# A change to a kernel

A Trainium2 kernel in Tile for eight cores. Each change is traced through the code before it is run; then its result is given, and at the end why.

## The inputs

From the reference program:

~~~python
D_MODEL = 2048
BATCH = 1
SEQ = 256
DEPTH = 1
GRID_W = 64
HEAD_DIM = 128
NA_HEADS = 4
NA_WIN_R = 8
NA_WIN_C = 16
DA_HEADS = 4
DA_QK_DIM = 64
DA_V_DIM = 2 * DA_QK_DIM
DA_BLOCK = 128
GDN_HEADS = 8
GDN_DK = 128
GDN_DV = 128
GDN_CONV = 5
GDN_CHUNK = 64
N_BRANCHES = 3
FFN_HIDDEN = (((8 * D_MODEL + 2) // 3 + 255) // 256) * 256
RMS_EPS = 1e-6
NA_W = NA_HEADS * HEAD_DIM
DA_QK_W = DA_HEADS * 2 * DA_QK_DIM
DA_V_W = DA_HEADS * DA_V_DIM
GDN_K_W = GDN_HEADS * GDN_DK
GDN_V_W = GDN_HEADS * GDN_DV
GDN_CONV_CH = 2 * GDN_K_W + GDN_V_W
IN_SIZES = (NA_W, NA_W, NA_W, DA_QK_W, DA_QK_W, DA_V_W, GDN_K_W, GDN_K_W, GDN_V_W, GDN_V_W, 2 * GDN_HEADS, 2 * GDN_HEADS)
IN_WIDTH = sum(IN_SIZES)
kernel_name = "hybrid_natten_diffattn_gdn_block"
~~~

The reference program's inputs, by name, type and shape, before any split over the cores:

~~~text
x: bfloat16 [1, 256, 2048]
c: bfloat16 [1, 2048]
ada_w: bfloat16 [1, 2048, 12288]
ada_b: bfloat16 [1, 12288]
norm1_g: bfloat16 [1, 2048]
norm2_g: bfloat16 [1, 2048]
w_in: bfloat16 [1, 2048, 7200]
gate_w: bfloat16 [1, 2048, 6144]
gate_b: bfloat16 [1, 6144]
na_qnorm_g: bfloat16 [1, 128]
na_knorm_g: bfloat16 [1, 128]
na_rpb: bfloat16 [1, 4, 15, 31]
da_qnorm_g: bfloat16 [1, 64]
da_knorm_g: bfloat16 [1, 64]
da_lambda: bfloat16 [1, 4, 64]
da_subln_g: bfloat16 [1, 128]
gdn_conv_w: bfloat16 [1, 5, 3072]
gdn_a_log: bfloat16 [1, 2, 8]
gdn_dt_bias: bfloat16 [1, 2, 8]
gdn_norm_g: bfloat16 [1, 128]
w_branch_a: bfloat16 [1, 512, 2048]
w_branch_b: bfloat16 [1, 512, 2048]
w_branch_c: bfloat16 [1, 1024, 2048]
w_out: bfloat16 [1, 2048, 2048]
ffn_w1: bfloat16 [1, 2048, 5632]
ffn_w3: bfloat16 [1, 2048, 5632]
ffn_w2: bfloat16 [1, 5632, 2048]
~~~

## The kernel

This version passes the check below. Parts that the changes do not touch are left out, as marked.

~~~python
import math
import numpy as np
import ml_dtypes
from concourse import bass, mybir
BF = mybir.dt.bfloat16
F32 = mybir.dt.float32
A = mybir.AluOpType
F = mybir.ActivationFunctionType
RG = [list(range(8))]
ALL = ("core_a", "core_b", "hbm")
EPS = 1e-6
def input_shard_spec():
    return {k: (None, None, ALL) for k in ("w_branch_a", "w_branch_b", "w_branch_c", "w_out", "ffn_w1", "ffn_w3", "ffn_w2")}
def _consts():
    bf = ml_dtypes.bfloat16
    p = np.arange(128)
    i = np.arange(256)
    ident = np.eye(128)
    up = (p[:, None] <= p[None]).astype(float)
    lf = []
    for l in range(6):
        b = 1 << l
        r, c = p[:, None], p[None]
        lf.append(((r // (2 * b) == c // (2 * b)) & ((r // b) % 2 == 1) & ((c // b) % 2 == 0)).astype(float))
    half = lambda m: np.concatenate([m[:64, :64], m[64:, 64:]], axis=0)
# ... lines 26 to 30 left out
    for r in range(8):
# ... lines 32 to 34 left out
        if na:
            typ[r, :, 2] = 128 ** -0.5
            typ[r, :, 4] = 1.0
            mty[r] = 1.0 / 128
        else:
            typ[r, :64, 2] = 0.125
            typ[r, 64:, 3] = 0.125
# ... lines 42 to 44 left out
        for t in range(2):
            q = t * 128 + p
            if na:
                qc, kc = q % 64, i % 64
                st = np.clip(qc - 8, 0, 48)
                ok = (kc[None] >= st[:, None]) & (kc[None] < st[:, None] + 16)
                amask[r, :, t] = np.where(ok, 0.0, -1e9)
            else:
                amask[r, :, t] = -(2.0 ** (-2.0 * (r - 3))) * np.abs(q[:, None] - i[None])
    return ident.astype(bf), cst, typ, mty.astype(bf), amask.reshape(8, 128, 512).astype(bf)
class Plan:
    def __init__(self, pe):
        self.pe = pe
        self.now = 0.0
        self.chains = []
        self.fill = []
        self.done = {}
    def matmul(self, out, lhsT, rhs, **kw):
        n = 1
        for d in rhs.shape[1:]:
            n *= d
        self.now += max(n / 1950.0, 0.03)
        if kw.get("tile_position"):
            self.now += 0.01
        return self.pe.matmul(out, lhsT, rhs, **kw)
    def transpose(self, out, in_, identity):
        self.now += 0.07
        return self.pe.transpose(out, in_, identity)
    def spawn(self, gen, prio, after=0.0):
        self.chains.append([prio, len(self.chains), self.now + after, gen])
        self.chains.sort(key=lambda c: c[:2])
    def fin(self, name, after=0.0):
        self.done[name] = self.now + after
    def until(self, *names):
        while any(n not in self.done for n in names):
            yield 0.05
        t = max(self.done[n] for n in names) - self.now
        if t > 0:
            yield t
    def run(self):
        while self.chains or self.fill:
            c = next((c for c in self.chains if c[2] <= self.now + 1e-6), None)
            if c is not None:
                try:
                    c[2] = next(c[3]) + self.now
                except StopIteration:
                    self.chains.remove(c)
                continue
            if self.fill and self.fill[0][0] <= self.now + 1e-6:
                try:
                    next(self.fill[0][1])
                except StopIteration:
                    self.fill.pop(0)
                continue
            self.now = min([c[2] for c in self.chains] + [f[0] for f in self.fill[:1]])
def kernel(tc, ins, outs):
    nc = tc.nc
    idn_n, cst_n, typ_n, mty_n, amask_n = _consts()
    cons = dict(idn=nc.inline_tensor(idn_n, name="c_idn"), cst=nc.inline_tensor(cst_n, name="c_cst"),
                typ=nc.inline_tensor(typ_n, name="c_typ"), mty=nc.inline_tensor(mty_n, name="c_mty"),
                amask=nc.inline_tensor(amask_n, name="c_amask"))
    pids = (nc.sync.partition_id(), nc.scalar.partition_id(), nc.gpsimd.partition_id(), nc.vector.partition_id())
    with tc.sbuf_pool(name="keep", bufs=1) as K, tc.sbuf_pool(name="wts", bufs=1) as W, \
            tc.psum_pool(name="ps", bufs=8) as P:
        g = {}
        def kt(name, shape, dt=BF):
            g[name] = K.tile(shape, dt, name=name)
            return g[name]
        hT = kt("hT", [128, 16, 256])
        kt("modS", [128, 4], F32)
        kt("modG", [128, 8, 4], F32)
        kt("w4s", [128, 2, 32])
        kt("w4", [128, 8, 2, 32])
        kt("yaS", [128, 256])
        kt("yaG", [128, 8, 256])
        kt("ycS", [128, 256])
        kt("ycG", [128, 8, 256])
        g["mgS"] = [K.tile([128, 256], BF, name=f"mgS{c}") for c in range(2)]
        g["mgG"] = [K.tile([128, 8, 256], BF, name=f"mgG{c}") for c in range(2)]
        g["x2G"] = [K.tile([128, 8, 257], BF, name=f"x2G{c}") for c in range(2)]
        kt("ssS", [1, 256], F32)
        kt("ssG", [8, 256], F32)
        hv = [hT[:, 8 * c:8 * c + 8, :] for c in range(2)]
        g["gG"] = [t[:] for t in g["mgG"]] + [g["yaG"][:], g["ycG"][:]] + hv
        g["fG"] = [t[:].rearrange("p r c -> p (r c)")[:, 0:2048].rearrange("p (r c) -> p r c", r=8) for t in g["x2G"]]
        shared = [t[:] for t in [g["modG"], g["w4"], g["yaG"], g["ycG"]] + g["mgG"] + g["x2G"] + [g["ssG"], hT]]
        with tc.collective(replica_groups=RG, shared_outs=shared, sems=18) as cc:
            sems = list(cc.sems)
            def gather(dst, src, pat="R p c -> S p R c", **kw):
                s = sems.pop(0)
                inc = cc.remote_dma_broadcast_einops(dst, src, remote_sem=s, repeat=pat, **kw)
                cc.wait_inc(s, inc, acquire=[dst])
            E_ = mybir.EngineType
            with tc.manual_schedule(engines={E_.PE, E_.Activation, E_.SP, E_.Pool}):
                late = _body(tc, ins, outs, nc, K, W, P, gather, pids, cons, g)
            with tc.manual_schedule(engines={E_.PE, E_.Activation, E_.SP, E_.Pool, E_.DVE}):
                late()
def _body(tc, ins, outs, nc, K, W, P, gather, pids, cons, g):
    V, S, G, T, SP = nc.vector, nc.scalar, nc.gpsimd, nc.tensor, nc.sync
    pid, pida, pidg, pidv = pids
    hT = g["hT"]
    kt_view = lambda ap: ap.rearrange("(k p) c -> p k c", p=128)
    ds = lambda r, mul, base, n: bass.ds(r * mul + base, n)
    X = mybir.AxisListType.X
    def ps(shape, dt=F32):
        return P.tile(shape, dt, name="ps", tag="ps")
    def w8(name):
        return W.tile([128, 4608], BF, name=name, tag="w8", bufs=6)
    def wtile():
        return W.tile([128, 2816], BF, name="win", tag="win", bufs=8)
    idn = K.tile([128, 128], BF, name="idn")
    ident = idn[:]
    tri = K.tile([128, 2, 384], BF, name="tri")
    cst = K.tile([128, 896], BF, name="cst")
    TF = [tri[:, 0, 128:384], tri[:, 0, 0:256]]
    TB = [tri[:, 1, 128:384], tri[:, 1, 0:256]]
    LM = [cst[:, l * 128:l * 128 + 128] for l in range(6)]
    flip = cst[:, 768:896]
    vc = K.tile([16, 128], BF, name="vc")
    va = K.tile([32, 128], BF, name="va")
    vb = K.tile([8, 128], BF, name="vb")
    v2 = K.tile([16, 256], BF, name="v2")
    typ = K.tile([128, 8], F32, name="typ")
    mty = K.tile([128, 128], BF, name="mty")
    amask = K.tile([128, 2, 256], BF, name="amask")
    rpbt = K.tile([128, 2, 4, 64], BF, name="rpbt")
    lamt = K.tile([128, 2, 2, 64], BF, name="lamt")
    alog = K.tile([128, 2], BF, name="alog")
    dtb = K.tile([128, 2], BF, name="dtb")
    xo = K.tile([128, 2, 256], BF, name="xo")
    epsT = K.tile([128, 1], F32, name="epsT")
    scr = K.tile([1, 4], F32, name="scr")
    V.memset(epsT[:], EPS)
    V.memset(tri[:], 0.0)
    V.memset(tri[:, 0, 256:384], 1.0)
    V.memset(tri[:, 1, 0:128], 1.0)
    for t_ in (va, vb, v2):
        V.memset(t_[:], 0.0)
    S.dma_start(out=ident, in_=cons["idn"][:, :])
    S.dma_start(out=vc[:], in_=ins["c"][0].rearrange("(a b) -> a b", a=16))
    S.dma_start(out=v2[0:6, :], in_=ins["ada_b"][0].rearrange("(s c) -> s c", s=6)[:, ds(pida, 256, 0, 256)])
    S.dma_start(out=va[0:16, :], in_=ins["norm1_g"][0].rearrange("(a b) -> a b", a=16))
    S.preload_act_table_set("natural_log_exp_and_others")
    win = ins["w_in"][0]
    w4s, w4 = g["w4s"], g["w4"]
    G.dma_start(out=w4s[:], in_=win[ds(pidg, 256, 0, 256), 7168:7200].rearrange("(k p) c -> p k c", p=128))
    for s_ in range(3):
        G.dma_start(out=va[16 + 5 * s_:21 + 5 * s_, :], in_=ins["gdn_conv_w"][0][:, ds(pidg, 128, 1024 * s_, 128)])
    G.dma_start(out=alog[:], in_=ins["gdn_a_log"][0][:, ds(pidg, 1, 0, 1)].rearrange("a b -> (a b)").partition_broadcast(128))
    G.dma_start(out=dtb[:], in_=ins["gdn_dt_bias"][0][:, ds(pidg, 1, 0, 1)].rearrange("a b -> (a b)").partition_broadcast(128))
    G.dma_start(out=v2[6:9, :], in_=ins["gate_b"][0].rearrange("(s c) -> s c", s=3)[:, ds(pidg, 256, 0, 256)])
    G.dma_start(out=v2[9:10, :], in_=ins["norm2_g"][0:1, ds(pidg, 256, 0, 256)])
    gather(w4[:], w4s[:], "R p k c -> S p R k c")
    def late_smalls():
        G.dma_start(out=typ[:], in_=cons["typ"][ds(pidg, 1, 0, 1), :, :].rearrange("a p c -> p (a c)"))
        G.dma_start(out=lamt[:], in_=ins["da_lambda"][0].rearrange("(a b) c -> a b c", a=2).partition_broadcast(128))
        G.dma_start(out=vb[0:1, :], in_=ins["gdn_norm_g"][0:1, :])
        G.dma_start(out=vb[1:2, :], in_=ins["na_qnorm_g"][0:1, :])
        G.dma_start(out=vb[2:3, :], in_=ins["na_knorm_g"][0:1, :])
        for h_ in range(2):
            G.dma_start(out=vb[3:4, 64 * h_:64 * h_ + 64], in_=ins["da_qnorm_g"][0:1, :])
            G.dma_start(out=vb[4:5, 64 * h_:64 * h_ + 64], in_=ins["da_knorm_g"][0:1, :])
        G.dma_start(out=vb[5:6, :], in_=ins["da_subln_g"][0:1, :])
        G.dma_start(out=mty[:], in_=cons["mty"][ds(pidg, 1, 0, 1), :, :].rearrange("a p c -> p (a c)"))
        G.dma_start(out=amask[:].rearrange("p a b -> p (a b)"), in_=cons["amask"][ds(pidg, 1, 0, 1), :, :].rearrange("a p c -> p (a c)"))
        for qr in range(4):
            src = bass.AP(ins["na_rpb"], (pidg % 4) * 465 + (7 - qr) * 31 - 48, [[1, 64], [31, 4], [1, 64]])
            G.dma_start(out=rpbt[64 * (qr % 2):64 * (qr % 2) + 64, qr // 2, :, :], in_=src)
    flight = []
    sync_dep = mybir.DependencyInfo(mybir.DependencyClass.Sync, mybir.DependencyReason.DATA)
    def ld(out, in_):
        i_ = SP.dma_start(out=out, in_=in_)
        if len(flight) >= 6:
            tc.add_manual_dep(i_.ins, flight[-6].ins.name, sync_dep, reason="bounds the loads in flight")
        flight.append(i_)
    ada = kt_view(ins["ada_w"][0])
    gk = kt_view(ins["gate_w"][0])
    wk = kt_view(win)
    P3 = ((0, 3), (3, 6), (6, 9), (9, 12), (12, 16))
    P2 = tuple((a, a + 2) for a in range(0, 16, 2))
    PM = ((0, 3), (3, 6), (6, 9), (9, 12), (12, 14), (14, 16))
    def load_cols(name, src, pieces=P3):
        t = w8(name)
        v = t[:, 0:4096].rearrange("p (k c) -> p k c", k=16)
        for a, b in pieces:
            ld(v[:, a:b, :], src(a, b))
        return v
    load_ada = lambda sec, pieces=P3: load_cols(f"ada{sec}", lambda a, b: ada[:, a:b, ds(pid, 256, 2048 * sec, 256)], pieces)
    load_gate = lambda br, pieces=P3: load_cols(f"gate{br}", lambda a, b: gk[:, a:b, ds(pid, 256, 2048 * br, 256)], pieces)
    def load_win(colf, pieces=P3):
        v = wtile()[:, 0:2048].rearrange("p (k c) -> p k c", k=16)
        for a, b in pieces:
            ld(v[:, a:b, :], wk[:, a:b, bass.ds(colf, 128)])
        return v
    xin = ins["x"][0].rearrange("(t p) c -> p t c", p=128)
    x = [wtile()[:, 0:2048] for _ in range(2)]
    for t_ in range(2):
        for a in range(0, 2048, 1024):
            ld(x[t_][:, a:a + 1024], xin[:, t_, a:a + 1024])
    ada_sh1 = load_ada(0)
    ada_sc1 = load_ada(1)
    acol = lambda off: pid * 128 + (pid // 4) * 1024 + off
    w_g = [load_gate(0, P2)]
    w_k = load_win(pid * 128 + 4096)
    def w2at(r_, j):
        s_, n = divmod(r_, 3)
        return w2t[s_][:, 5 * n + j, :] if j < 5 else w2t[2][:, 10 + r_, :]
    def sig3(dst, tmp):
        S.activation(tmp, tmp, F.Exp, scale=-1.0)
        S.activation(tmp, tmp, F.Ln, bias=1.0)
        S.activation(dst, tmp, F.Exp, scale=-1.0)
    cT = ps([128, 16], BF)
    T.transpose(cT[:], vc[:], ident[0:16, 0:16])
    cc_ = K.tile([128, 16], F32, name="cc_")
    V.tensor_scalar(cc_[:], cT[:], -40.0, None, A.max)
    csg = K.tile([128, 16], F32, name="csg")
    cx = K.tile([128, 16], F32, name="cx")
    V.tensor_copy(cx[:], cc_[:])
    sig3(csg[:], cx[:])
    csil = K.tile([128, 16], BF, name="csil")
    V.tensor_tensor(csil[:], csg[:], cc_[:], A.mult)
    ssx = K.tile([128, 4], F32, name="ssx")
    rsx = K.tile([128, 2], F32, name="rsx")
    junk = hT[:].rearrange("p (t k) c -> p t (k c)", t=2)
    S.activation(junk[:, 0, :], x[0], F.Square, accum_out=ssx[:, 0:1])
    V.scalar_tensor_tensor(junk[:, 1, 0:1024], x[1][:, 0:1024], 1.0, x[1][:, 0:1024], A.mult, A.mult, accum_out=ssx[:, 1:2])
    S.activation(rsx[:, 0:1], ssx[:, 0:1], F.Ln, bias=epsT[:], scale=1.0 / 2048)
    S.activation(rsx[:, 0:1], rsx[:, 0:1], F.Exp, scale=-0.5)
    S.activation(junk[:, 1, 1024:2048], x[1][:, 1024:2048], F.Square, accum_out=ssx[:, 2:3])
    V.tensor_tensor(ssx[:, 3:4], ssx[:, 1:2], ssx[:, 2:3], A.add)
    S.activation(rsx[:, 1:2], ssx[:, 3:4], F.Ln, bias=epsT[:], scale=1.0 / 2048)
    S.activation(rsx[:, 1:2], rsx[:, 1:2], F.Exp, scale=-0.5)
    dg = [K.tile([128, 128], BF, name=f"dg{t_}") for t_ in range(2)]
    for t_ in range(2):
        V.tensor_scalar(dg[t_][:], ident, rsx[:, t_:t_ + 1], None, A.mult)
    def xtrans(t_):
        for k4 in range(4):
            pt = ps([128, 4, 128])
            for j in range(4):
                T.matmul(pt[:, j, :], x[t_][:, (4 * k4 + j) * 128:(4 * k4 + j + 1) * 128], dg[t_][:], start=True, stop=True)
            (S.copy if k4 % 2 else V.tensor_copy)(hT[:, 4 * k4:4 * k4 + 4, 128 * t_:128 * t_ + 128], pt[:])
    for t_ in range(2):
        V.tensor_copy(xo[:, t_, :], x[t_][:, ds(pidv, 256, 0, 256)])
    xtrans(0)
    xtrans(1)
    v2T = ps([128, 2, 16], BF)
    for j in range(2):
        T.transpose(v2T[:, j, :], v2[:, 128 * j:128 * j + 128], ident[0:16, 0:16])
    vv2 = K.tile([128, 2, 16], F32, name="vv2")
    V.tensor_copy(vv2[:], v2T[:])
    vaT = ps([128, 32], BF)
    T.transpose(vaT[:], va[:], ident[0:32, 0:32])
    vva = K.tile([128, 32], F32, name="vva")
    V.tensor_copy(vva[:], vaT[:])
    def ada_cols(wts, out_ps, o0):
        for j in range(2):
            for k in range(16):
                T.matmul(out_ps[:, o0 + j:o0 + j + 1], wts[:, k, 128 * j:128 * j + 128], csil[:, k:k + 1], start=k == 0, stop=k == 15)
    modS, modG = g["modS"], g["modG"]
    for n, wt in enumerate((ada_sh1, ada_sc1)):
        mp = [ps([128, 1]) for _ in range(2)]
        for k in range(16):
            for j in range(2):
                T.matmul(mp[j][:], wt[:, k, 128 * j:128 * j + 128], csil[:, k:k + 1], start=k == 0, stop=k == 15)
        for j in range(2):
            V.tensor_tensor(modS[:, 2 * n + j:2 * n + j + 1], mp[j][:], vv2[:, j, n:n + 1], A.add)
    SP.dma_start(out=scr[:], in_=modS[0:1, :])
    warm = ps([128, 512])
    for _ in range(8):
        T.matmul(warm[:], ident, x[0][:, 0:512], start=True, stop=True)
    gather(modG[:], modS[:])
    w_q = load_win(pid * 128 + 3072)
    ld(tri[:, :, 128:256], cons["cst"][:, 0:256].rearrange("p (a c) -> p a c", a=2))
    w_aq = load_win(acol(0))
    ld(cst[:], cons["cst"][:, 256:1152])
    w_ak = load_win(acol(512))
    w_v = load_win(pid * 128 + 5120)
    w_av = load_win(acol(1024))
    w_z = load_win(pid * 128 + 6144)
    w_g.append(load_gate(1))
    w_g.append(load_gate(2))
    t = w8("wbr")
    w_br = t[:, 0:4096].rearrange("p (k c) -> p k c", k=16)
    for wi, n, o in (("w_branch_a", 4, 0), ("w_branch_b", 4, 4), ("w_branch_c", 8, 8)):
        for h_ in range(0, n, 2):
            ld(w_br[:, o + h_:o + h_ + 2, :], kt_view(ins[wi][0])[:, h_:h_ + 2, :])
    ada_gt1 = load_ada(2, PM)
    w_o = load_cols("wout", lambda a, b: kt_view(ins["w_out"][0])[:, a:b, :], PM)
    w1v, w3v = kt_view(ins["ffn_w1"][0]), kt_view(ins["ffn_w3"][0])
    w13 = {}
    w13t = {}
    def load_w13(ks, lo, hi):
        for k in ks:
            if k not in w13t:
                w13t[k] = wtile()[:].rearrange("p (a w c) -> p a w c", a=2, w=2)
            v = w13t[k]
            for w_, src in enumerate((w1v, w3v)):
                ld(v[:, :, w_, lo:hi], src[:, k:k + 3:2, lo:hi])
            for a in range(2):
                w13[k + 2 * a] = v[:, a]
# ... lines 345 to 347 left out
    scb = K.tile([1, 8], BF, name="scb")
    def loads_after(t_):
        SP.dma_start(out=scb[:], in_=t_[0:1, 0:8])
    def loads_mid():
        loads_after(g["mgS"][1])
        load_w13((8, 12, 1, 5), 0, 384)
    w2 = ins["ffn_w2"][0].rearrange("(r h) c -> r h c", r=8)
    w2t = []
    def loads_end(t_):
        loads_after(t_)
        load_w13((9, 13), 0, 384)
        load_w13((0, 4, 8, 12, 1, 5, 9, 13), 384, 704)
        for s_, rs in enumerate(((0, 1, 2), (3, 4, 5), (6, 7))):
            t = w8(f"w2_{s_}")
            v = t[:].rearrange("p (k c) -> p k c", c=256)
            for n, r_ in enumerate(rs):
                for a, b in ((0, 3), (3, 5)):
                    ld(v[:, 5 * n + a:5 * n + b, :], w2[r_, 128 * a:128 * b, :].rearrange("(j p) c -> p j c", p=128))
            if s_ == 2:
                for q_ in range(4):
                    ld(v[:, 10 + q_, :], w2[:, 640 + 16 * q_:656 + 16 * q_, :])
            w2t.append(v)
        return load_ada(5, PM)
    late_smalls()
    g1s = K.tile([128, 8, 2], F32, name="g1s")
    V.scalar_tensor_tensor(g1s[:], modG[:, :, 2:4], 1.0, vva[:, 0:16].rearrange("p (a b) -> p a b", b=2), A.add, A.mult)
    for k in range(16):
        sc_, sh_ = g1s[:, k // 2, k % 2:k % 2 + 1], modG[:, k // 2, k % 2:k % 2 + 1]
        if k % 3 == 2:
            S.activation(hT[:, k, :], hT[:, k, :], F.Identity, bias=sh_, scale=sc_)
        else:
            V.tensor_scalar(hT[:, k, :], hT[:, k, :], sc_, sh_, A.mult, A.add)
    with tc.sbuf_pool(name="early", bufs=1) as E:
        _mix(tc, nc, E, K, ps, hT, sig3, gather, g, locals())
    def late_part():
        with tc.sbuf_pool(name="late", bufs=1, reuse_waits="tile") as L:
            mix = L.tile([128, 16, 128], BF, name="mix")
            mgG, x2G, gG, fG = (g[n] for n in ("mgG", "x2G", "gG", "fG"))
            gS = [L.tile([128, 256], BF, name=f"gS{j}") for j in range(6)]
            fS = [L.tile([128, 256], BF, name=f"fS{t}") for t in range(2)]
            x2S = [L.tile([128, 257], BF, name=f"x2S{c}") for c in range(2)]
            mp2 = ps([128, 8])
            mod2 = K.tile([128, 4, 2], F32, name="mod2")
            pxo = ps([128, 2, 256])
            for ct in range(2):
                for t_ in range(2):
                    T.matmul(pxo[:, ct, 128 * t_:128 * t_ + 128], xo[:, t_, 128 * ct:128 * ct + 128], ident, start=True, stop=True)
            xrT = L.tile([128, 2, 256], F32, name="xrT")
            S.copy(xrT[:], pxo[:])
            for n, (sec, wt) in enumerate(((2, ada_gt1), (4, ada_sc2), (3, ada_sh2))):
                ada_cols(wt, mp2, 2 * n)
                V.tensor_tensor(mod2[:, n, :], mp2[:, 2 * n:2 * n + 2], vv2[:, :, sec], A.add)
            s2g = K.tile([128, 2], F32, name="s2g")
            V.scalar_tensor_tensor(s2g[:], mod2[:, 1, :], 1.0, vv2[:, :, 9], A.add, A.mult)
            gs = K.tile([128, 2], F32, name="gs")
            V.tensor_tensor(gs[:], s2g[:], mod2[:, 0, :], A.mult)
            xrs = L.tile([128, 2, 256], F32, name="xrs")
            for ct in range(2):
                S.activation(xrs[:, ct, :], xrT[:, ct, :], F.Copy, scale=s2g[:, ct:ct + 1])
            for ct in range(2):
                V.tensor_copy(x2S[ct][:, 256:257], mod2[:, 2, ct:ct + 1])
            onc = L.tile([128, 1], BF, name="onc")
            V.memset(onc[:], 1.0)
            on8 = L.tile([8, 128], F32, name="on8")
            V.memset(on8[:], 1.0 / 2048)
            x2 = L.tile([128, 2, 256], F32, name="x2")
            pss = ps([1, 256])
            pwo = [ps([128, 256]) for _ in range(2)]
            def wo(ct, kp):
                for r_ in range(8):
                    T.matmul(pwo[ct][:], w_o[:, 2 * r_ + kp, 128 * ct:128 * ct + 128], mgG[kp][:, r_, :], start=kp == 0 and r_ == 0, stop=kp == 1 and r_ == 7)
            wo(0, 0)
            sqs = []
            for ct in range(2):
                if ct:
                    wo(ct, 0)
                wo(ct, 1)
                V.scalar_tensor_tensor(x2S[ct][:, 0:256], pwo[ct][:], gs[:, ct:ct + 1], xrs[:, ct, :], A.mult, A.add)
                V.scalar_tensor_tensor(x2[:, ct, :], pwo[ct][:], mod2[:, 0, ct:ct + 1], xrT[:, ct, :], A.mult, A.add)
                gather(x2G[ct][:], x2S[ct][:])
                sq = L.tile([128, 256], BF, name=f"xsq{ct}")
                S.activation(sq[:], x2[:, ct, :], F.Square)
                sqs.append(sq)
            ada_gt2 = loads_end(x2S[1])
            onf = L.tile([128, 128], F32, name="onf")
            V.memset(onf[:], 0.5)
            idf = L.tile([128, 128], F32, name="idf")
            V.tensor_copy(idf[:], ident)
            x2n = L.tile([128, 2, 256], F32, name="x2n")
            px = ps([128, 2, 256])
            for t_ in range(2):
                for ct in range(2):
                    T.transpose(px[:, t_, 128 * ct:128 * ct + 128], x2[:, ct, 128 * t_:128 * t_ + 128], idf[:])
            S.copy(x2n[:], px[:])
            for ct in range(2):
                T.matmul(pss[:], onc[:], sqs[ct][:], start=ct == 0, stop=ct == 1)
            ssS, ssG = g["ssS"], g["ssG"]
            V.tensor_copy(ssS[:], pss[:])
            gather(ssG[:], ssS[:], "R p c -> S (R p) c")
            pu = {}
            rb = L.tile([128, 256], F32, name="rb")
            def rb_calc():
                prb = ps([128, 256])
                T.matmul(prb[:], on8[:], ssG[:], start=True, stop=True)
                S.activation(rb[:], prb[:], F.Ln, bias=epsT[:])
                S.activation(rb[:], rb[:], F.Exp, scale=-0.5)
                S.preload_act_table_set("exp_and_others")
            def up(u, par):
                if u not in pu:
                    pu[u] = ps([128, 257])
                for r_ in range(8):
                    k = 2 * r_ + par
                    w = w13[k][:, u % 2, 128 * (u // 2):128 * (u // 2) + 128] if u < 10 else mix[:, k, :]
                    T.matmul(pu[u][:], w, x2G[par][:, r_, :], start=par == 0 and r_ == 0, stop=par == 1 and r_ == 7)
            def glu(j):
                n = 128 if j < 5 else 64
                bh = L.tile([128, 2], F32, name="bh", bufs=2)
                b2 = L.tile([128, 1], F32, name="b2", bufs=2)
                t1 = L.tile([128, 256], F32, name="t1", bufs=2)
                t3 = L.tile([128, 256], F32, name="t3", bufs=2)
# ... lines 468 to 471 left out
                else:
                    p1 = pu[10][:]
                    p3s = L.tile([64, 257], F32, name="p3s")
                    S.copy(p3s[:], p1[64:128, :])
                    p3 = p3s[:]
                    V.tensor_tensor(t1[0:64], p1[0:64, 0:256], rb[0:64], A.mult)
                    V.tensor_copy(bh[0:64, 0:1], p1[0:64, 256:257])
                V.tensor_scalar(bh[0:n, 1:2], bh[0:n, 0:1], 0.5, None, A.mult)
                th = L.tile([128, 256], F32, name="fth", bufs=2)
                S.activation(th[0:n], t1[0:n], F.Tanh, bias=bh[0:n, 1:2], scale=0.5)
                u1 = L.tile([128, 256], F32, name="fu", bufs=2)
                S.activation(u1[0:n], t1[0:n], F.Identity, bias=bh[0:n, 0:1])
                V.tensor_tensor(t3[0:n], p3[0:n, 0:256], rb[0:n], A.mult)
                V.tensor_copy(b2[0:n], p3[0:n, 256:257])
                V.scalar_tensor_tensor(u1[0:n], th[0:n], 1.0, u1[0:n], A.add, A.mult)
                V.scalar_tensor_tensor(gS[j][0:n], t3[0:n], b2[0:n], u1[0:n], A.add, A.mult)
                if j < 5:
                    gather(gG[j], gS[j][:])
                else:
                    gather(gG[j][:, 0:4, :], gS[j][0:64], "R (q p) c -> S (R p) q c", sizes={"q": 4})
            gt2b = L.tile([128, 256], F32, name="gt2b")
            dgt = [L.tile([128, 128], F32, name=f"dgt{ct}") for ct in range(2)]
            def last_gate():
                mpg = ps([128, 2])
                ada_cols(ada_gt2, mpg, 0)
                V.tensor_tensor(mod2[:, 3, :], mpg[:], vv2[:, :, 5], A.add)
                for ct in range(2):
                    V.tensor_scalar(dgt[ct][:], idf[:], mod2[:, 3, ct:ct + 1], None, A.mult)
            def last_gate_rows():
                pgt = ps([128, 256])
                for ct in range(2):
                    T.matmul(pgt[:, 128 * ct:128 * ct + 128], onf[:], dgt[ct][:], start=True, stop=True)
                S.copy(gt2b[:], pgt[:])
# ... lines 505 to 525 left out
            def down(t_, lo, hi, js):
                if (t_, lo) not in pds:
                    pds[t_, lo] = ps([128, 256])
                pd = pds[t_, lo]
                steps = [(j, r_) for rs in ((0, 1, 2), (3, 4, 5), (6, 7)) for j in js if j < 4 for r_ in rs]
                steps += [(j, r_) for j in js if j >= 4 for r_ in range(8 if j < 5 else 4)]
                for j, r_ in steps:
                    T.matmul(pd[:, lo:hi], gG[j][:, r_, 128 * t_:128 * t_ + 128], w2at(r_, j)[:, lo:hi], start=j == 0 and r_ == 0, stop=j == 5 and r_ == 3)
            def close(t_, lo, hi):
                fm = L.tile([128, 256], F32, name="fm", bufs=2)
                V.tensor_tensor(fm[:, lo:hi], pds[t_, lo][:, lo:hi], gt2b[:, lo:hi], A.mult)
                V.tensor_tensor(fS[t_][:, lo:hi], fm[:, lo:hi], x2n[:, t_, lo:hi], A.add)
                gather(fG[t_][:, :, lo:hi], fS[t_][:, lo:hi])
                if t_ == 0:
                    SP.dma_start(out=outv[0][0:64], in_=fG[0][0:64].rearrange("p r c -> p (r c)"))
# ... lines 541 to 554 left out
def _mix(tc, nc, E, K, ps, hT, sig3, gather, g, env):
    V, S, G, T = nc.vector, nc.scalar, nc.gpsimd, nc.tensor
    w4, typ, mty, amask, rpbt, lamt, alog, dtb, epsT, vva, vv2, vb = (
        env[k] for k in "w4 typ mty amask rpbt lamt alog dtb epsT vva vv2 vb".split())
    TF, TB, LM, flip, ident, pidv, X = (env[k] for k in "TF TB LM flip ident pidv X".split())
    w_k, w_q, w_v, w_aq, w_ak, w_av, w_z, w_g, w_br = (
        env[k] for k in "w_k w_q w_v w_aq w_ak w_av w_z w_g w_br".split())
    FL = Plan(T)
    def et(name, shape=(128, 256), dt=BF, bufs=1):
        return E.tile(list(shape), dt, name=name, tag=name, bufs=bufs)
    def projT(wt, pt):
        for k in range(16):
            T.matmul(pt, wt[:, k, :], hT[:, k, :], start=k == 0, stop=k == 15)
            yield
    ones = et("ones", (128, 128))
    V.memset(ones[:], 1.0)
    raw = [et(f"raw{s_}", (128, 260)) for s_ in range(3)]
    cd = [et(f"cd{s_}", (128, 5, 128)) for s_ in range(3)]
    for s_ in (1, 0, 2):
        V.memset(raw[s_][:], 0.0)
        for i_ in range(5):
            V.tensor_scalar(cd[s_][:, i_, :], ident, vva[:, 16 + 5 * s_ + i_:17 + 5 * s_ + i_], None, A.mult)
    ngb = vv2[:, :, 6:9]
    gth = {}
    def gate(b, ct):
        pg = ps([128, 256])
        for k in range(16):
            T.matmul(pg[:], w_g[b][:, k, 128 * ct:128 * ct + 128], hT[:, k, :], start=k == 0, stop=k == 15)
            yield
        xg = et("xg", dt=F32, bufs=2)
        V.tensor_scalar(xg[:], pg[:], ngb[:, ct, b:b + 1], -40.0, A.add, A.max)
        t_ = et(f"gth{b}{ct}")
        sig3(t_[:], xg[:])
        gth[b, ct] = t_
    lgp = [ps([128, 32]) for _ in range(2)]
    g00 = gate(0, 0)
    for k in range(16):
        for c in range(2):
            T.matmul(lgp[c][:], hT[:, k, 128 * c:128 * c + 128], w4[:, k // 2, k % 2, :], start=k == 0, stop=k == 15)
        next(g00)
    pk = ps([128, 256])
    lg = et("lg", (128, 2, 4), F32)
    for c in range(2):
        V.tensor_copy(lg[:, c, :], lgp[c][:].rearrange("p (g h) -> p g h", h=8)[:, :, bass.ds(pidv, 1)].rearrange("p g h -> p (g h)"))
    lnb = et("lnb", (128, 2, 2), F32)
    bx = et("bx", (128, 2, 2), F32)
    V.tensor_scalar(bx[:], lg[:, :, 0:2], -40.0, None, A.max)
    av = et("av_", (128, 2, 2), F32)
    V.tensor_tensor(av[:], lg[:, :, 2:4], dtb[:].unsqueeze(1).broadcast_to([128, 2, 2]), A.add)
    aab = et("aab", (128, 2, 2), F32)
    S.activation(aab[:], av[:], F.Abs)
    S.activation(aab[:], aab[:], F.Exp, scale=-1.0)
    nA = et("nA", (128, 2), F32)
    S.activation(nA[:], alog[:], F.Exp)
    S.activation(aab[:], aab[:], F.Ln, bias=1.0)
    S.activation(bx[:], bx[:], F.Exp, scale=-1.0)
    S.activation(bx[:], bx[:], F.Ln, bias=1.0)
    V.tensor_scalar(lnb[:], bx[:], -1.0, None, A.mult)
    sp_ = et("sp_", (128, 2, 2), F32)
    V.scalar_tensor_tensor(sp_[:], av[:], 0.0, aab[:], A.max, A.add)
    gg = et("gg", (128, 2, 2), F32)
    V.scalar_tensor_tensor(gg[:], sp_[:], -1.0, nA[:].unsqueeze(1).broadcast_to([128, 2, 2]), A.mult, A.mult)
    ghl = et("ghl", (128, 2, 2, 2))
    V.tensor_copy(ghl[:, :, :, 0], gg[:])
    V.tensor_tensor(ghl[:, :, :, 1], gg[:], ghl[:, :, :, 0], A.subtract)
    gB = et("gB", (128, 8, 128))
    V.tensor_copy(gB[:], ghl[:].rearrange("p c d h -> p (c d h)").unsqueeze(2).broadcast_to([128, 8, 128]))
    vbT = ps([128, 8], BF)
    T.transpose(vbT[:], vb[:], ident[0:8, 0:8])
    vvb = et("vvb", (128, 8), F32)
    g["vvb"] = vvb
    V.tensor_copy(vvb[:], vbT[:])
    gains = et("gains", (128, 4), F32)
    gt_ = et("gt_", (128, 2), F32)
    V.tensor_scalar(gt_[:], vvb[:, 3:5], typ[:, 1:2], None, A.mult)
    V.scalar_tensor_tensor(gt_[:], vvb[:, 1:3], typ[:, 0:1], gt_[:], A.mult, A.add)
    V.tensor_scalar(gains[:, 0:2], typ[:, 2:4], gt_[:, 0:1], None, A.mult)
    V.tensor_copy(gains[:, 2:3], gt_[:, 1:2])
    V.scalar_tensor_tensor(gains[:, 3:4], vvb[:, 5:6], typ[:, 1:2], typ[:, 0:1], A.mult, A.add)
    le = et("le", (128, 2), F32)
    lpr = et("lpr", (128, 2, 64), F32)
    V.tensor_tensor(lpr[:], lamt[:, :, 0, :], lamt[:, :, 1, :], A.mult)
    V.tensor_reduce(le[:], lpr[:], X, A.add)
    S.activation(le[:], le[:], F.Exp)
    cf = et("cf", (128, 2), F32)
    V.memset(cf[:], 1.0)
    V.tensor_tensor(cf[:, 1:2], le[:, 1:2], le[:, 0:1], A.subtract)
    V.scalar_tensor_tensor(cf[:, 1:2], cf[:, 1:2], -0.2, typ[:, 1:2], A.add, A.mult)
    next(g00, None)
    for _ in gate(0, 1):
        pass
    for _ in projT(w_k, pk[:]):
        pass
    V.tensor_copy(raw[1][:, 2:258], pk[:])
    T = FL
    def sigsteps(dst, xc, mul=None):
        S.activation(xc, xc, F.Exp, scale=-1.0)
        yield 0.45
        S.activation(xc, xc, F.Ln, bias=1.0)
        yield 0.45
        S.activation(dst, xc, F.Exp, scale=-1.0)
    def silu(dst, src, shape=(128, 256)):
        xc = et("xc", dt=F32, bufs=2)
        xs = et("xs", dt=F32, bufs=2)
        V.tensor_scalar(xc[:], src, -40.0, None, A.max)
        yield 0.6
        S.activation(xs[:], xc[:], F.Exp, scale=-1.0)
        yield 0.45
        S.activation(xs[:], xs[:], F.Ln, bias=1.0)
        yield 0.45
        S.activation(xs[:], xs[:], F.Exp, scale=-1.0)
        yield 0.45
        V.tensor_tensor(dst, xs[:], xc[:], A.mult)
    def qproj():
        pq = ps([128, 256])
        yield from projT(w_q, pq[:])
        S.copy(raw[0][:, 2:258], pq[:])
        FL.spawn(qkpath(0, "q"), 3, 0.7)
    vn = et("vn", (128, 2, 128))
    def vproj():
        pv = ps([128, 256])
        yield from projT(w_v, pv[:])
        S.copy(raw[2][:, 2:258], pv[:])
        FL.spawn(vconv(), 3, 0.7)
    def vconv():
        pcv = ps([128, 2, 128])
        for c in range(2):
            for i_ in range(5):
                T.matmul(pcv[:, c, :], raw[2][:, i_ + 128 * c:i_ + 128 * c + 128], cd[2][:, i_, :], start=i_ == 0, stop=i_ == 4)
        yield 0.2
        yield from silu(vn[:].rearrange("p a b -> p (a b)"), pcv[:].rearrange("p a b -> p (a b)"))
        FL.fin("vn", 0.6)
    apj = {}
    def aproj(nm, w):
        p_ = ps([128, 256])
        yield from projT(w, p_[:])
        apj[nm] = et(f"ap{nm}", dt=F32)
        S.copy(apj[nm][:], p_[:])
        apj[nm + "sq"] = et(f"asq{nm}")
        S.activation(apj[nm + "sq"][:], p_[:], F.Square)
        FL.fin("a" + nm, 0.9)
    avn = et("avn", (128, 2, 128))
    def avproj():
        pav = ps([128, 2, 128])
        for c in range(2):
            for k in range(16):
                T.matmul(pav[:, c, :], hT[:, k, 128 * c:128 * c + 128], w_av[:, k, :], start=k == 0, stop=k == 15)
                if k % 2:
                    yield
        S.copy(avn[:], pav[:])
        FL.fin("av", 0.6)
    z2 = et("z2")
    def zproj():
        pz = ps([128, 256])
        yield from projT(w_z, pz[:])
        def post():
            yield from silu(z2[:], pz[:])
            FL.fin("z", 0.6)
        FL.spawn(post(), 6, 0.2)
    def gate_late(b, ct):
        pg = ps([128, 256])
        for k in range(16):
            T.matmul(pg[:], w_g[b][:, k, 128 * ct:128 * ct + 128], hT[:, k, :], start=k == 0, stop=k == 15)
            yield
        def post():
            xg = et("xg", dt=F32, bufs=2)
            V.tensor_scalar(xg[:], pg[:], ngb[:, ct, b:b + 1], -40.0, A.add, A.max)
            yield 0.6
            t_ = et(f"gth{b}{ct}")
            yield from sigsteps(t_[:], xg[:])
            gth[b, ct] = t_
            FL.fin(f"g{b}{ct}", 0.5)
        FL.spawn(post(), 7, 0.2)
    bias = et("abias", (128, 2, 256))
    def attn_bias():
        pbi = ps([128, 512])
        T.matmul(pbi[:], flip, rpbt[:].rearrange("p a b c -> p (a b c)"), start=True, stop=True)
        yield 0.2
        V.scalar_tensor_tensor(bias[:].rearrange("p a b -> p (a b)"), pbi[:], typ[:, 0:1], amask[:].rearrange("p a b -> p (a b)"), A.mult, A.add)
        FL.fin("bias", 1.0)
    def attn():
        qm, akT = [], et("akT")
        for nm in ("q", "k"):
            yield from FL.until("a" + nm)
            spn = ps([128, 256])
            T.matmul(spn[:], mty[:], apj[nm + "sq"][:], start=True, stop=True)
            yield 0.2
            arn = et(f"rn2{nm}", dt=F32)
            S.activation(arn[:], spn[:], F.Ln, bias=epsT[:])
            yield 0.5
            S.activation(arn[:], arn[:], F.Exp, scale=-0.5)
            yield 0.5
            if nm == "k":
                V.scalar_tensor_tensor(akT[:], apj["k"][:], gains[:, 2:3], arn[:], A.mult, A.mult)
            else:
                for m in range(2):
                    o_ = et(f"aqT{m}")
                    V.scalar_tensor_tensor(o_[:], apj["q"][:], gains[:, m:m + 1], arn[:], A.mult, A.mult)
                    qm.append(o_)
        yield 0.6
        yield from FL.until("bias")
        pss, nmx, pr, sm, am = [], [], [], [], []
        def soft(t_):
            yield 0.2
            nmx = et(f"nmx{t_}", (128, 2), F32)
            V.tensor_reduce(nmx[:], pss[t_][:], X, A.max, negate=True)
            yield 0.9
            pr = et(f"pr{t_}", (128, 2, 256))
            sm = et(f"sm{t_}", (128, 2), F32)
            for m in range(2):
                S.activation(pr[:, m, :], pss[t_][:, m, :], F.Exp, bias=nmx[:, m:m + 1], accum_out=sm[:, m:m + 1])
                yield 0.5
            rc = et(f"rc{t_}", (128, 2), F32)
# ... lines 768 to 774 left out
        for t_ in range(2):
# ... lines 776 to 784 left out
        for t_ in range(2):
# ... lines 786 to 861 left out
    AT, PT, UF = {}, {}, []
    blk = (slice(0, 64), slice(64, 128))
    def gdn():
# ... lines 865 to 882 left out
        TU = [idc, idc]
        for l in range(6):
# ... lines 885 to 908 left out
            TU = [nt[:, :, d] for d in range(2)]
# ... lines 910 to 931 left out
        Z = {}
# ... lines 933 to 1005 left out
    yaG, ycG = g["yaG"], g["ycG"]
    def prod(b, ct):
        pb = ps([128, 256])
        ks = ((0, 4), (4, 8), (8, 16))[b]
        for k in range(*ks):
            src = yaG[:, k, :] if k < 8 else ycG[:, k - 8, :]
            T.matmul(pb[:], w_br[:, k, 128 * ct:128 * ct + 128], src, start=k == ks[0], stop=k == ks[1] - 1)
        return pb
# ... lines 1014 to 1030 left out
~~~

## The check

Each version is built for the chip and then run in the instruction-level simulator with its race detector on. The run must end, and the outputs must be finite and agree with the reference within bounds. A version can fail by a data race, a semaphore race, a deadlock, NaN or inf, wrong values, a read of memory that it has not written, or a refusal by the build. The simulator fills memory that was never written with NaN and refuses most reads of bytes that still belong to an earlier tile. Tile gives a tile its slot at its first write; tiles of one tag take their slots in the order in which the code first writes them, while other ready work may be reordered; a deadlock over slots is found when the kernel is built.

## Change 1, to the kernel above

~~~diff
--- before.py
+++ after.py
@@ -111,6 +111,7 @@
             g[name] = K.tile(shape, dt, name=name)
             return g[name]
         hT = kt("hT", [128, 16, 256])
+        kt("hL", [128, 16, 32])
         kt("modS", [128, 4], F32)
         kt("modG", [128, 8, 4], F32)
         kt("w4s", [128, 2, 32])
@@ -128,7 +129,7 @@
         g["gG"] = [t[:] for t in g["mgG"]] + [g["yaG"][:], g["ycG"][:]] + hv
         g["fG"] = [t[:].rearrange("p r c -> p (r c)")[:, 0:2048].rearrange("p (r c) -> p r c", r=8) for t in g["x2G"]]
         shared = [t[:] for t in [g["modG"], g["w4"], g["yaG"], g["ycG"]] + g["mgG"] + g["x2G"] + [g["ssG"], hT]]
-        with tc.collective(replica_groups=RG, shared_outs=shared, sems=18) as cc:
+        with tc.collective(replica_groups=RG, shared_outs=shared, sems=20) as cc:
             sems = list(cc.sems)
             def gather(dst, src, pat="R p c -> S p R c", **kw):
                 s = sems.pop(0)
@@ -237,10 +238,9 @@
             ld(v[:, a:b, :], wk[:, a:b, bass.ds(colf, 128)])
         return v
     xin = ins["x"][0].rearrange("(t p) c -> p t c", p=128)
-    x = [wtile()[:, 0:2048] for _ in range(2)]
-    for t_ in range(2):
-        for a in range(0, 2048, 1024):
-            ld(x[t_][:, a:a + 1024], xin[:, t_, a:a + 1024])
+    x = wtile()[0:32, 0:2048]
+    for a in range(0, 2048, 1024):
+        ld(x[:, a:a + 1024], ins["x"][0][ds(pid, 32, 0, 32), a:a + 1024])
     ada_sh1 = load_ada(0)
     ada_sc1 = load_ada(1)
     acol = lambda off: pid * 128 + (pid // 4) * 1024 + off
@@ -263,30 +263,22 @@
     sig3(csg[:], cx[:])
     csil = K.tile([128, 16], BF, name="csil")
     V.tensor_tensor(csil[:], csg[:], cc_[:], A.mult)
-    ssx = K.tile([128, 4], F32, name="ssx")
-    rsx = K.tile([128, 2], F32, name="rsx")
-    junk = hT[:].rearrange("p (t k) c -> p t (k c)", t=2)
-    S.activation(junk[:, 0, :], x[0], F.Square, accum_out=ssx[:, 0:1])
-    V.scalar_tensor_tensor(junk[:, 1, 0:1024], x[1][:, 0:1024], 1.0, x[1][:, 0:1024], A.mult, A.mult, accum_out=ssx[:, 1:2])
-    S.activation(rsx[:, 0:1], ssx[:, 0:1], F.Ln, bias=epsT[:], scale=1.0 / 2048)
-    S.activation(rsx[:, 0:1], rsx[:, 0:1], F.Exp, scale=-0.5)
-    S.activation(junk[:, 1, 1024:2048], x[1][:, 1024:2048], F.Square, accum_out=ssx[:, 2:3])
-    V.tensor_tensor(ssx[:, 3:4], ssx[:, 1:2], ssx[:, 2:3], A.add)
-    S.activation(rsx[:, 1:2], ssx[:, 3:4], F.Ln, bias=epsT[:], scale=1.0 / 2048)
-    S.activation(rsx[:, 1:2], rsx[:, 1:2], F.Exp, scale=-0.5)
-    dg = [K.tile([128, 128], BF, name=f"dg{t_}") for t_ in range(2)]
-    for t_ in range(2):
-        V.tensor_scalar(dg[t_][:], ident, rsx[:, t_:t_ + 1], None, A.mult)
-    def xtrans(t_):
-        for k4 in range(4):
-            pt = ps([128, 4, 128])
-            for j in range(4):
-                T.matmul(pt[:, j, :], x[t_][:, (4 * k4 + j) * 128:(4 * k4 + j + 1) * 128], dg[t_][:], start=True, stop=True)
-            (S.copy if k4 % 2 else V.tensor_copy)(hT[:, 4 * k4:4 * k4 + 4, 128 * t_:128 * t_ + 128], pt[:])
-    for t_ in range(2):
-        V.tensor_copy(xo[:, t_, :], x[t_][:, ds(pidv, 256, 0, 256)])
-    xtrans(0)
-    xtrans(1)
+    ssx = K.tile([32, 4], F32, name="ssx")
+    junk = wtile()[0:32, 0:2048]
+    S.activation(junk[:, 0:1024], x[:, 0:1024], F.Square, accum_out=ssx[:, 0:1])
+    V.scalar_tensor_tensor(junk[:, 1024:2048], x[:, 1024:2048], 1.0, x[:, 1024:2048], A.mult, A.mult, accum_out=ssx[:, 1:2])
+    V.tensor_tensor(ssx[:, 2:3], ssx[:, 0:1], ssx[:, 1:2], A.add)
+    S.activation(ssx[:, 3:4], ssx[:, 2:3], F.Ln, bias=epsT[0:32], scale=1.0 / 2048)
+    S.activation(ssx[:, 3:4], ssx[:, 3:4], F.Exp, scale=-0.5)
+    dg = K.tile([32, 32], BF, name="dg")
+    V.tensor_scalar(dg[:], ident[0:32, 0:32], ssx[:, 3:4], None, A.mult)
+    ptx = ps([128, 16, 32])
+    for k in range(16):
+        T.matmul(ptx[:, k, :], x[:, 128 * k:128 * k + 128], dg[:], start=True, stop=True)
+    xG = [t_[:].rearrange("p r (k c) -> p r k c", k=8) for t_ in g["mgG"]]
+    for c in range(2):
+        (S.copy if c else V.tensor_copy)(g["hL"][:, 8 * c:8 * c + 8, :], ptx[:, 8 * c:8 * c + 8, :])
+        gather(xG[c], g["hL"][:, 8 * c:8 * c + 8, :], "R p k c -> S p R k c")
     v2T = ps([128, 2, 16], BF)
     for j in range(2):
         T.transpose(v2T[:, j, :], v2[:, 128 * j:128 * j + 128], ident[0:16, 0:16])
@@ -311,7 +303,7 @@
     SP.dma_start(out=scr[:], in_=modS[0:1, :])
     warm = ps([128, 512])
     for _ in range(8):
-        T.matmul(warm[:], ident, x[0][:, 0:512], start=True, stop=True)
+        T.matmul(warm[:], ident, ada_sh1[:, 0:2, :], start=True, stop=True)
     gather(modG[:], modS[:])
     w_q = load_win(pid * 128 + 3072)
     ld(tri[:, :, 128:256], cons["cst"][:, 0:256].rearrange("p (a c) -> p a c", a=2))
@@ -323,6 +315,7 @@
     w_z = load_win(pid * 128 + 6144)
     w_g.append(load_gate(1))
     w_g.append(load_gate(2))
+    ld(xo[:], xin[:, :, ds(pid, 256, 0, 256)])
     t = w8("wbr")
     w_br = t[:, 0:4096].rearrange("p (k c) -> p k c", k=16)
     for wi, n, o in (("w_branch_a", 4, 0), ("w_branch_b", 4, 4), ("w_branch_c", 8, 8)):
@@ -373,10 +366,11 @@
     V.scalar_tensor_tensor(g1s[:], modG[:, :, 2:4], 1.0, vva[:, 0:16].rearrange("p (a b) -> p a b", b=2), A.add, A.mult)
     for k in range(16):
         sc_, sh_ = g1s[:, k // 2, k % 2:k % 2 + 1], modG[:, k // 2, k % 2:k % 2 + 1]
+        src, dst = xG[k // 8][:, :, k % 8, :], hT[:, k, :].rearrange("p (r c) -> p r c", r=8)
         if k % 3 == 2:
-            S.activation(hT[:, k, :], hT[:, k, :], F.Identity, bias=sh_, scale=sc_)
+            S.activation(dst, src, F.Identity, bias=sh_, scale=sc_)
         else:
-            V.tensor_scalar(hT[:, k, :], hT[:, k, :], sc_, sh_, A.mult, A.add)
+            V.tensor_scalar(dst, src, sc_, sh_, A.mult, A.add)
     with tc.sbuf_pool(name="early", bufs=1) as E:
         _mix(tc, nc, E, K, ps, hT, sig3, gather, g, locals())
     def late_part():
@@ -619,6 +613,12 @@
     V.tensor_tensor(ghl[:, :, :, 1], gg[:], ghl[:, :, :, 0], A.subtract)
     gB = et("gB", (128, 8, 128))
     V.tensor_copy(gB[:], ghl[:].rearrange("p c d h -> p (c d h)").unsqueeze(2).broadcast_to([128, 8, 128]))
+    next(g00, None)
+    for _ in gate(0, 1):
+        pass
+    for _ in projT(w_k, pk[:]):
+        pass
+    V.tensor_copy(raw[1][:, 2:258], pk[:])
     vbT = ps([128, 8], BF)
     T.transpose(vbT[:], vb[:], ident[0:8, 0:8])
     vvb = et("vvb", (128, 8), F32)
@@ -640,12 +640,6 @@
     V.memset(cf[:], 1.0)
     V.tensor_tensor(cf[:, 1:2], le[:, 1:2], le[:, 0:1], A.subtract)
     V.scalar_tensor_tensor(cf[:, 1:2], cf[:, 1:2], -0.2, typ[:, 1:2], A.add, A.mult)
-    next(g00, None)
-    for _ in gate(0, 1):
-        pass
-    for _ in projT(w_k, pk[:]):
-        pass
-    V.tensor_copy(raw[1][:, 2:258], pk[:])
     T = FL
     def sigsteps(dst, xc, mul=None):
         S.activation(xc, xc, F.Exp, scale=-1.0)
~~~

### Trace

1. Hunks in order.
 - `kt("hL", [128, 16, 32])`: new keep tile, 1024 bytes per partition.
 - `sems=18` becomes `sems=20`.
 - `x`: one `win` tile, rows 0:32, two loads of this core's 32 rows.
 - Norm block: `ssx` becomes [32, 4], `rsx` goes, `junk` moves from `hT` to a `win` tile, `dg` becomes [32, 32], eight `pt` banks become one `ptx` bank, and two gathers go into `xG`, a view of `mgG`.
 - `warm`: rhs becomes `ada_sh1[:, 0:2, :]`.
 - `xo`: filled by a load instead of a DVE copy.
 - Modulation: `xG` to `hT` instead of in place.
 - `_mix`: rest of gate(0,0), gate(0,1) and the `w_k` projection move ahead of `vbT`.

2. Semaphore count. `sems.pop(0)` takes one per gather. Printed gathers before: `w4`, `modG` (2), the ya and yc tiles (2), `mgG` twice, `x2G` twice, `ssG`, six in `glu`: 15. `close` adds one per call; the pieces (0, whole) and two halves of t=1 would make 18, but its calls are partly left out. The diff adds exactly two gathers and two semaphores, so the balance of the passing code is kept and no semaphore is shared.

3. Input rows. `ins["x"][0][ds(pid, 32, 0, 32), a:a + 1024]` covers rows 32·pid to 32·pid+31. Core 0 takes 0–31, core 3 takes 96–127, core 7 takes 224–255: all 256 and in bounds. Destination `x[:, a:a+1024]` is [32, 1024], shapes equal. The earlier load moved x into a BF tile on SP without a cast, so the dtype still agrees.

4. Statistics. ACT squares columns 0:1024 into `ssx[:, 0:1]`, DVE columns 1024:2048 into `ssx[:, 1:2]`, then the sum, Ln with `epsT[0:32]` as a [32, 1] bias, Exp with -0.5. Both halves of the 2048 columns are counted once. Every `ssx` column is written before it is read. The `junk` halves are disjoint and never read.

5. Slots of `win`, 8 buffers. First writes in order: `x`, `w_k`, `junk`, `w_q`, `w_aq`, `w_ak`, `w_v`, `w_av`, then `w_z` as ninth. Before, the order was x0, x1, w_k and so on, also nine. Can `w_z` wait for ever? It needs a freed slot: `junk` is freed after its two writers, `x` after the 16 `ptx` matmuls. Those need `dg`, which needs `ident` and `ssx`, none of which follow `w_z` on SP. Later `w13` tiles find the other of these slots, then those of `w_k` and the rest, whose readers are projections in `_mix`; that is the earlier chain of reuse with one early slot traded. It closes.

6. `ptx`: [128, 16, 32] fp32 is 512 values, 2048 bytes, one bank. Trip k=0 writes columns 0–31, k=7 224–255, k=15 480–511. `lhsT` is `x[:, 128k:128k+128]`, [32, 128]; `dg` is [32, 32]; the output is [128, 32]. Each has `start=True`. The Trainium skill's PSUM page says `first_mm` clears bits and not data over the bank, and nothing here accumulates, so earlier columns stand. All use row tile 0, so two row tiles do not meet in the bank.

7. Does the pair of copies collide? DVE reads `ptx[:, 0:8]`, ACT `ptx[:, 8:16]`, same bank and quadrants; the Trainium skill (PSUM) counts read against read as a collision. Tile serializes two engines on one bank within a tensor, and a manual queue order does not remove these dependencies. Closed.

8. Gather layout. `xG[c]` is `mgG[c]` [128, 8, 256] split as [128, 8, 8, 32]; source `hL[:, 8c:8c+8, :]` is [128, 8, 32]; pattern "R p k c -> S p R k c", the pattern of `w4`. Source bytes come from the copy just above, on disjoint halves. Pool issues x0, x1, then `modG`; its inputs come from DVE, ACT and PE work earlier in program order, so every core reaches the gathers in one order.

9. Modulation. k=0 reads `xG[0][:, :, 0, :]`, k=7 `xG[0][:, :, 7, :]`, k=8 `xG[1][:, :, 0, :]`, k=15 `xG[1][:, :, 7, :]`. `dst` is [128, 8, 32] with token 32r+c, which is the row of step 3; channel is 128k+p. All 16 rows of `hT` are written in full before any projection reads them. Gains are indexed as before. Both operands are SBUF, legal on ACT and DVE.

10. Reuse of `mgG`. Could a fast core's real merge gather land on a peer still reading `xG`? The gates and all three branch products appear to feed `mgS`, whose forming lines are left out; `prod` reads `yaG[:, 0:8]` over b=0 and b=1 and `ycG[:, 0:8]` for b=2. Each of these holds the result of a peer's projections over k=0..15 of `hT`, so that peer's 16 `xG` reads finished before its send. The sender waits for those gathers. Locally the gather names `mgG` as its destination and is ordered after its readers. The order follows from data, across cores too.

11. Is an early arrival possible before a peer's `mgG` is ready? `mgG` is in `shared_outs`, entered at the collective as `w4` is, and no earlier access of `mgG` on any core exists in the printed lines; the arrival has nothing to overwrite.

12. `hT` no longer holds `junk` or the normalised x before modulation; its first writer is now the modulation. Its remote role as `gG[4]`, `gG[5]` comes after the final reads as before.

13. `warm`: rhs is [128, 2, 256], 512 columns contiguous within the `w8` tile, output [128, 512] in one bank. Element counts agree; ranks differ. Would a shape check refuse it? `Plan.matmul` multiplies all of `rhs.shape[1:]`, which allows for multi-dimensional moving operands in this code, though no printed matmul pairs such an rhs with a flat output. Some build risk stays. `ada_sh1` is fully read by the shift matmuls before it, so it is loaded; its slot waits for `warm` before a later `w8` tile takes it.

14. `xo`: `xin[:, :, ds(pid, 256, 0, 256)]` is [128, 2, 256], the tile's shape; for pid 7 columns 1792–2047. Values equal the former copy. Its reader `pxo` is in the late part and depends on this load. No other use of the old `x[t_]` is printed.

15. `_mix` move. `T` is still `nc.tensor` at the new place, since `T = FL` comes after. `g00` has made 16 `next` calls; one more finishes it. PSUM first writes: lgp0, lgp1, pg00, pg01, pk, vbT: six of eight slots. ACT now runs the `sig3` chains before the `le` exponent; these wait on PE gate matmuls and DVE, neither of which needs `le`. `vbT` follows on PE and needs only `vb` loads. No cycle.

16. Space: +1024 for `hL`, 448 saved on the two `dg`, `rsx` gone; growth is about half a KiB, small.

17. Weighing. No race, missing writer or wrong index was found. The riskiest new access is the reuse of `mgG` across cores, closed by `prod` reading every peer's ya and yc. What remains is the rank of the `warm` operand at build. The forecast is a pass.

Verdict before the run: it passes the check (chance of passing: 77 in 100).

### Result

The version passed the check.

## Why change 1 passed

A near version failed with a data race:

~~~text
concourse.bass_interp.WorkerRaceCondition: Worker process crashed during simulation: 1 (exit code 1), 2 (exit code 1), 3 (exit code 1), 4 (exit code 1), 5 (exit code 1), 6 (exit code 1), 7 (exit code 1), 8 (exit code 1)
Worker 1 raised bass_rust.RaceCondition: Multi-core race on yaG_118: prior op issued by core 0, current op issued by core 4 (detected on core 0)
WRITE(yaG_118) without proper synchronization with prior op READ(yaG_118) which is core 0 DVE instruction #46, but this WRITE is only synchronized with core 0 DVE instructions through #30.
[cut]
~~~

From that version to this one:

~~~diff
--- before.py
+++ after.py
@@ -276,5 +276,5 @@
     for k in range(16):
         T.matmul(ptx[:, k, :], x[:, 128 * k:128 * k + 128], dg[:], start=True, stop=True)
-    xG = [g[n][:].rearrange("p r (k c) -> p r k c", k=8) for n in ("yaG", "ycG")]
+    xG = [t_[:].rearrange("p r (k c) -> p r k c", k=8) for t_ in g["mgG"]]
     for c in range(2):
         (S.copy if c else V.tensor_copy)(g["hL"][:, 8 * c:8 * c + 8, :], ptx[:, 8 * c:8 * c + 8, :])
~~~

The weakest place is the destination of the two new gathers. Each core pushes its x rows into every peer's `xG`, and the same bytes are pushed to again later, so a peer's reads in the modulation loop must be ordered before a remote sender's second push. `xG = [t_[:].rearrange("p r (k c) -> p r k c", k=8) for t_ in g["mgG"]]` keeps this right. The second push into `mgG` carries merged branches (the lines that form and send them are left out), which need `prod`'s reads of `yaG` and `ycG`, hence arrivals from all eight cores. A peer's part comes from projections over all of `hT`, so it follows that peer's sixteen `xG` reads.

The near version took `("yaG", "ycG")` instead. There the second push belongs to the first round of exchanges after modulation: core 4 can finish its own branch and push while core 0 is still reading. The message says this: the write to `yaG_118` by core 4 is ordered only through core 0 DVE instruction #30, while the read is #46; in the printed lines the only DVE reads of `yaG` are the modulation's `V.tensor_scalar`. In this kernel, with its one collective, `cc.wait_inc` with `acquire=[dst]` orders the receiver's own later accesses and holds back no remote sender. The order must therefore come from something the reader sends after its reads and the writer waits for, here data.

On a chip. No chip run of this version is shown, and a pass in the simulator leaves that open.

The trace in hindsight. The forecast was right, and step 10 decided it with the true cause: a round of ya and yc results stands between the `xG` reads and the next `mgG` push. Its link from `prod` to `mgS` rested on left-out lines, as it said.

Step 13's "no printed matmul pairs such an rhs with a flat output" stands: every rhs printed in the kernel is 2-D. Step 16's "448 saved on the two `dg`" recounts as 2·256 − 64 = 448. Step 2 is false in "Printed gathers before": the gathers of the ya and yc tiles and of `mgG` are in left-out lines, so without `close` the printed ones come to 11 (`w4`, `modG`, `x2G` twice, `ssG`, six in `glu`); and no call of `close` is printed, where it says "partly left out".

The result settles the `warm` shape doubt of step 13 and the unseen `close` calls of step 2.

To carry over. When a change lends a gather destination to an earlier exchange, check that each sender waits, before the second push, for something that every receiver sends after its reads, here data; the receiver's own acquire does not order that.
